# A change to a kernel

A Trainium2 kernel in Tile. Each change is traced through the code before it is run; then its result is given, and at the end why.

## The inputs

From the reference program:

~~~python
D_MODEL = 1024
BATCH = 1
SEQ = 512
DEPTH = 1
GRID_W = 64
CTX_LEN = 256
EPS = 1e-6
N_MOD = 6
SSD_EXPAND = 2
D_SSD = SSD_EXPAND * D_MODEL
SSD_HEADDIM = 64
SSD_HEADS = D_SSD // SSD_HEADDIM
SSD_GROUPS = 4
SSD_HPG = SSD_HEADS // SSD_GROUPS
SSD_STATE = 128
SSD_CONV = 3
SSD_CHUNK = 128
D_BC = SSD_GROUPS * SSD_STATE
D_XBC = D_SSD + 2 * D_BC
DT_MIN = 1e-3
DT_MAX = 1e-1
ATT_HEADS = 16
ATT_KV_HEADS = 4
ATT_GROUP = ATT_HEADS // ATT_KV_HEADS
ATT_HEADDIM = 64
WINDOW = 128
ATT_BLOCK = 128
D_Q = ATT_HEADS * ATT_HEADDIM
D_KV = ATT_KV_HEADS * ATT_HEADDIM
ROPE_BASE = 10000.0
D_FF = 2816
FFN_CONV = 3
N_BRANCH = 2
Z0 = 0
XBC0 = Z0 + D_SSD
DT0 = XBC0 + D_XBC
Q0 = DT0 + 2 * SSD_HEADS
K0 = Q0 + D_Q
V0 = K0 + D_KV
G0 = V0 + D_KV
D_IN = G0 + N_BRANCH * D_MODEL
kernel_name = 'hybrid_ssd_swa_convffn_dit_block'
_drawn_inputs = setup_inputs
def setup_inputs(seed: int = 0) -> dict:
    key = jax.random.key(seed)
    ks = jax.random.split(key, 24)
    f32 = jnp.float32
    def nrm(k, shape, scale):
        return jax.random.normal(k, shape, f32) * scale
    dt0 = jnp.exp(jax.random.uniform(ks[10], (DEPTH, 2, SSD_HEADS), f32,
                                     math.log(DT_MIN), math.log(DT_MAX)))
    return {
        'x': nrm(ks[0], (BATCH, SEQ, D_MODEL), 1.0),
        'c': nrm(ks[1], (BATCH, D_MODEL), 1.0),
        'ctx': nrm(ks[2], (BATCH, CTX_LEN, D_MODEL), 1.0),
        'c_ctx': nrm(ks[3], (D_MODEL,), 1.0),
        'w_mod': nrm(ks[4], (DEPTH, D_MODEL, N_MOD * D_MODEL), 0.5 * D_MODEL ** -0.5),
        'b_mod': nrm(ks[5], (DEPTH, N_MOD * D_MODEL), 0.01),
        'norm1_g': 1.0 + nrm(ks[6], (DEPTH, D_MODEL), 0.05),
        'norm2_g': 1.0 + nrm(ks[7], (DEPTH, D_MODEL), 0.05),
        'w_in': nrm(ks[8], (DEPTH, D_MODEL, D_IN), D_MODEL ** -0.5),
        'ssd_conv_w': nrm(ks[9], (DEPTH, SSD_CONV, D_XBC), SSD_CONV ** -0.5),
        'ssd_conv_b': nrm(ks[11], (DEPTH, D_XBC), 0.01),
        'ssd_dt_bias': dt0 + jnp.log(-jnp.expm1(-dt0)),
        'ssd_a_log': jnp.log(jax.random.uniform(ks[12], (DEPTH, 2, SSD_HEADS), f32, 1.0, 16.0)),
        'ssd_d': 1.0 + nrm(ks[13], (DEPTH, SSD_HEADS), 0.1),
        'ssd_norm_g': 1.0 + nrm(ks[14], (DEPTH, D_SSD), 0.05),
        'w_o_ssd': nrm(ks[15], (DEPTH, D_SSD, D_MODEL), D_SSD ** -0.5),
        'w_o_att': nrm(ks[16], (DEPTH, D_Q, D_MODEL), D_Q ** -0.5),
        'att_sink': nrm(ks[17], (DEPTH, ATT_HEADS), 0.5),
        'w_out': nrm(ks[18], (DEPTH, D_MODEL, D_MODEL), D_MODEL ** -0.5),
        'w_up': nrm(ks[19], (DEPTH, D_MODEL, 2 * D_FF), D_MODEL ** -0.5),
        'ffn_conv_w': nrm(ks[20], (DEPTH, FFN_CONV, 2 * D_FF), FFN_CONV ** -0.5),
        'ffn_conv_b': nrm(ks[21], (DEPTH, 2 * D_FF), 0.01),
        'w_down': nrm(ks[22], (DEPTH, D_FF, D_MODEL), D_FF ** -0.5),
        'final_g': 1.0 + nrm(ks[23], (D_MODEL,), 0.05),
    }
def setup_inputs(seed=0):
    import zlib
    import numpy as np
    out = dict(_drawn_inputs(seed))
    spreads = {}
    factors = {'ctx': 3.87,
     'b_mod': 5.243,
     'norm1_g': 4.355,
     'norm2_g': 3.575,
     'ssd_conv_b': 23.441,
     'ssd_d': 55.552,
     'ssd_norm_g': 6.632,
     'att_sink': 8.0,
     'ffn_conv_b': 8.0}
    for name, (base, spread) in spreads.items():
        noise = np.random.default_rng([zlib.crc32(name.encode()), seed]).standard_normal(out[name].shape)
        drawn = base * np.exp(spread * noise) if base else spread * noise
        out[name] = __import__('jax').numpy.asarray(drawn.astype(out[name].dtype))
    for name, factor in factors.items():
        out[name] = (out[name] * factor).astype(out[name].dtype)
    return out
~~~

## The kernel

This version passes the check below. Parts that the changes do not touch are left out, as marked.

~~~python
from contextlib import ExitStack
import numpy as np
import concourse.bass as bass
import concourse.tile as tile
from concourse import bacc, bass_utils, mybir
from concourse._compat import with_exitstack
F32 = mybir.dt.float32
F32R = mybir.dt.float32r
U8 = mybir.dt.uint8
AF = mybir.ActivationFunctionType
ALU = mybir.AluOpType
AX = mybir.AxisListType
PSUM = bass.MemoryType.PSUM
DRAM = bass.MemoryType.DRAM
P = 128
D = 1024
L = 512
LC = 256
KT = D // P
EPS = 1e-6
NFF = 22
NEG = -1e30
V_BMOD = 0
V_N1 = 48
V_N2 = 56
V_FG = 64
V_SG = 72
V_CW = 88
V_CB = 160
V_FW = 184
V_FB = 316
NV = 360
def raw(ap):
    return ap.bitcast(F32)
# ... lines 35 to 64 left out
):
    nc = tc.nc
    V, S, G, T = nc.vector, nc.scalar, nc.gpsimd, nc.tensor
    cpool = ctx.enter_context(tc.tile_pool(name="cpool", bufs=1))
    wpool = ctx.enter_context(tc.tile_pool(name="wpool", bufs=2))
    hpool = ctx.enter_context(tc.tile_pool(name="hpool", bufs=1))
    tpool = ctx.enter_context(tc.tile_pool(name="tpool", bufs=2))
    dpool = ctx.enter_context(tc.tile_pool(name="dpool", bufs=1, space=DRAM))
    banks_ = {}
    def psum_pools(**sizes):
        if banks_:
            banks_["s"].close()
        s = banks_["s"] = ExitStack()
        for name, (n, w) in sizes.items():
            pool = s.enter_context(tc.tile_pool(name="p" + name, bufs=n, space=PSUM, reuse_waits="tile"))
            banks_[name] = pool, w
    def bank(name):
        pool, w = banks_[name]
        return pool.tile([P, 512 * w], F32, tag=name, name=name)
    psum_pools(acc=(3, 1), mis=(5, 1))
    ctx.callback(lambda: banks_["s"].close())
    def dump(name, ap):
        if dbg is not None and name in dbg:
            nc.sync.dma_start(dbg[name], ap)
    def accb():
        return bank("acc")
    def misb():
        return bank("mis")
    TMP = {"ta": 3, "tb": 2, "tc": 2, "te": 2, "tm": 1}
    def tmp(tag):
        return tpool.tile([P, 512], F32, tag=tag, name=tag, bufs=TMP[tag])
# ... lines 96 to 110 left out
    for i in range(24):
        src["x", i] = wx[i], 1024
    for i in range(2 * NFF):
        src["up", i] = wup[i], 1024
    def load_raw(key):
        a, n = src[key]
        r = wpool.tile([P, 1024], F32, tag="raw", name="wraw", bufs=3)
        nc.sync.dma_start(r[:, :n], a)
        return r, n
    def split(r, n, hi, lo):
        S.copy(hi[:, :n], r[:, :n])
        V.tensor_tensor(lo[:, :n], r[:, :n], raw(hi[:, :n]), ALU.subtract)
    def load(key):
        r, n = load_raw(key)
        if key[0] == "m":
            return r
        hi = wpool.tile([P, 1024], F32R, tag="whi", name="whi", bufs=2)
        lo = wpool.tile([P, 1024], F32R, tag="wlo", name="wlo", bufs=2)
        split(r, n, hi, lo)
        return hi, lo
    def run(prog, ahead=1):
        seq = [k for keys, _ in prog for k in keys]
        have, nload, nuse = {}, 0, 0
        for keys, fn in prog:
            nuse += len(keys)
            while nload < min(nuse + ahead, len(seq)):
                have[seq[nload]] = load(seq[nload])
                nload += 1
            fn(*[have.pop(k) for k in keys])
    def weave(a, b):
        r, n, m = [], len(a), len(b)
        for i in range(n):
            r.append(a[i])
            r += b[i * m // n : (i + 1) * m // n]
        return r
    BETWEEN = []
    def gemm(targets, w, nk=KT, m=P, k0=0, first=True, last=True, ks=None):
        hi, lo = w
        for k in range(nk) if ks is None else ks:
            wh, wl = hi[:, k * m : (k + 1) * m], lo[:, k * m : (k + 1) * m]
            a, b = first and k == 0, last and k == nk - 1
            for ps, xh, xl in targets:
                T.matmul(ps, wh, xh[:, k0 + k, :], start=a, stop=False)
                T.matmul(ps, wh, xl[:, k0 + k, :], start=False, stop=False)
            for ps, xh, xl in targets:
                T.matmul(ps, wl, xh[:, k0 + k, :], start=False, stop=b)
            if BETWEEN and k % 3 == 1:
                BETWEEN.pop(0)()
    ident = cpool.tile([P, P], F32, name="ident")
    vec = cpool.tile([P, NV], F32, name="vec")
    ccs = cpool.tile([P, KT, 2], F32, name="ccs")
    bcs = cpool.tile([P, 48], F32, name="bcs")
    nsink = cpool.tile([P, 16], F32, name="nsink")
    dtv = cpool.tile([64, 2], F32, name="dtv")
    sel = cpool.tile([P, P], U8, name="sel")
    ones = cpool.tile([P, P], F32, name="ones")
    rmsc = cpool.tile([P, 2], F32, name="rmsc")
    phalf = cpool.tile([P, 4], F32, name="phalf")
    csil = cpool.tile([P, KT, 2], F32, name="csil")
    half = cpool.tile([P, NV - V_CW], F32, name="half")
    a1 = cpool.tile([P, KT, 2], F32, name="a1")
    s1 = cpool.tile([P, KT, 2], F32, name="s1")
    bp1 = cpool.tile([P, KT], F32, name="bp1")
    mod2 = cpool.tile([P, 32], F32, name="mod2")
    ta_d = dpool.tile([8, P, L], F32, name="ta_d")
    ts_d = dpool.tile([8, P, L], F32, name="ts_d")
    zs_d = dpool.tile([16, P, L], F32, name="zs_d")
    ao_d = dpool.tile([8, P, L], F32, name="ao_d")
    yz_d = dpool.tile([16, P, L], F32, name="yz_d")
    cs_d = dpool.tile([64, L], F32, name="cs_d")
    tt_d = dpool.tile([64, 4], F32, name="tt_d")
    def col(base, i):
        return vec[:, base + i : base + i + 1]
    def hcol(base, i):
        return half[:, base - V_CW + i : base - V_CW + i + 1]
    def rms_sums(ps, part, nblk, c, first, last):
        for i in range(nblk):
            T.matmul(
                ps[:, i : i + 1], part[:, i * P : (i + 1) * P], rmsc[:, c : c + 1],
                start=first and i == 0, stop=last, skip_group_check=True,
            )
    def rms_root(ps, nblk, eps):
        rs = cpool.tile([P, 4], F32, tag="rs", name="rs", bufs=2)
        ms = cpool.tile([P, 4], F32, tag="ms", name="ms", bufs=2)
        V.tensor_scalar_add(ms[:, :nblk], ps[:, :nblk], eps)
        G.tensor_tensor(rs[:, :nblk], ms[:, :nblk], phalf[:, :nblk], ALU.pow)
        return rs
    def rms_spread(rs, nblk, late=False):
        pb = misb()
        for i in range(nblk):
            m = T.transpose(pb[:, i * P : (i + 1) * P], rs[:, i : i + 1].to_broadcast([P, P]), ident)
            if i == 0 and late:
                tc.keep_in_program_order(m)
        return pb
    def rms_finish(ps, nblk, eps):
        return rms_spread(rms_root(ps, nblk, eps), nblk)
    def rms_sums_of(parts, nblk, c, eps):
        ps = misb()
        for n, part in enumerate(parts):
            rms_sums(ps, part, nblk, c, n == 0, n == len(parts) - 1)
        return rms_root(ps, nblk, eps)
    def rms_scale(parts, nblk, c, eps):
        return rms_spread(rms_sums_of(parts, nblk, c, eps), nblk)
    def in_sbuf(pb, nblk, name):
        full = hpool.tile([P, nblk * P], F32, tag="rbc%d" % nblk, name=name)
        S.copy(full, pb[:, : nblk * P])
        return full
    hlh = hpool.tile([P, KT, L], F32R, tag="hlh", name="hlh")
    hll = hpool.tile([P, KT, L], F32R, tag="hll", name="hll")
    hch = hpool.tile([P, KT, LC], F32R, tag="hch", name="hch")
    hcl = hpool.tile([P, KT, LC], F32R, tag="hcl", name="hcl")
    LAT = lambda ps: (ps[:, :L], hlh, hll)
    CTX = lambda ps: (ps[:, :LC], hch, hcl)
    ssq = hpool.tile([P, L], F32, name="ssq")
    apool = ExitStack()
    ap = apool.enter_context(tc.tile_pool(name="apool", bufs=1))
    cosb = ap.tile([P, L], F32, name="cosb")
    sinb = ap.tile([P, L], F32, name="sinb")
    winm = ap.tile([P, 896], F32, name="winm")
    banks_first = {}
    with tc.tile_pool(name="spool", bufs=1) as sp:
        xs_ = sp.tile([P, KT, L], F32, name="xsb")
        xc_ = sp.tile([P, KT, LC], F32, name="xcb")
        csil32 = sp.tile([P, KT, 32], F32, name="csil32")
        sel2 = sp.tile([P, 2], F32, name="sel2")
        def load_mod(i):
            t = sp.tile([P, 4, 256], F32, tag="wm", name="wm", bufs=5)
            nc.sync.dma_start(t, wm1[i].rearrange("p (k c) -> p k c", k=4))
            return t
        def load_w0(j):
            r = sp.tile([P, 640], F32, tag="w0", name="w0", bufs=3)
            nc.sync.dma_start(r, w0[j])
            return r
# ... lines 244 to 256 left out
        V.memset(ones, 1.0)
        S.activation(csil, ccs, AF.Tanh, scale=0.5)
        V.scalar_tensor_tensor(csil, csil, 1.0, ccs, ALU.add, ALU.mult)
        V.tensor_scalar_mul(csil, csil, 0.5)
# ... lines 261 to 263 left out
        V.tensor_scalar_add(bp1, vec[:, V_BMOD + 8 : V_BMOD + 16], 1.0)
        pmod, pkc, pq0 = accb(), accb(), accb()
        def mod(j):
            for u in range(2):
                i = 2 * j + u
                w = mod_raw.pop(i) if i in mod_raw else load_mod(i)
                for k in range(4):
                    z = slice(32 * k, 32 * k + 32)
                    T.matmul(pmod[z, 0:256], csil32[:, 4 * u + k, :], w[:, k, :], start=u == 0, stop=u == 1)
            row = tmp("tm")[:, :256]
            S.copy(row, pmod[:, 0:256])
            for i in range(2):
                T.matmul(pmod[:, 256 + 2 * i : 258 + 2 * i], row[:, i * P : (i + 1) * P], sel2, start=True, stop=True)
            V.tensor_scalar(s1[:, j, :], pmod[:, 256:258], col(V_BMOD, j), None, ALU.add)
            V.tensor_scalar(a1[:, j, :], pmod[:, 258:260], bp1[:, j : j + 1], col(V_N1, j), ALU.add, ALU.mult)
        def rms_in(x_, q, n, name):
            for k in range(KT):
                if k == 0:
                    S.activation(q, x_[:, k, :], AF.Square)
                else:
                    sq = tmp(("ta", "tb")[k % 2])[:, :n]
                    S.activation(sq, x_[:, k, :], AF.Square)
                    V.tensor_tensor(q, q, sq, ALU.add)
            return in_sbuf(rms_scale([q], n // P, 0, EPS), n // P, name)
        r_l = rms_in(xs_, ssq, L, "r_l")
        mod(0)
        r_c = rms_in(xc_, tmp("te")[:, :LC], LC, "r_c")
        pk = [misb(), misb()]
        pv = [misb(), misb(), misb()]
        W0 = {}
        def norm(j):
            hi = sp.tile([P, 640], F32R, tag="w0h", name="w0h", bufs=2)
            lo = sp.tile([P, 640], F32R, tag="w0l", name="w0l", bufs=2)
            for i, (x_, r_, hh, hl) in enumerate(((xs_, r_l, hlh, hll), (xc_, r_c, hch, hcl))):
                a, s = a1[:, j, i : i + 1], s1[:, j, i : i + 1]
                xr = x_[:, j, :]
                V.scalar_tensor_tensor(xr, xr, a, r_, ALU.mult, ALU.mult)
                S.activation(hh[:, j, :], xr, AF.Identity, bias=s)
                V.scalar_tensor_tensor(hl[:, j, :], xr, s, raw(hh[:, j, :]), ALU.add, ALU.subtract)
                if i == 0:
                    split(w0_raw.pop(j), 640, hi, lo)
            W0[j] = hi, lo
        def products(j):
            hi, lo = W0.pop(j)
            st, en = j == 0, j == KT - 1
            def stat(c, po, hh, hl, st, en, **kw):
                wh, wl = hi[:, c * P : (c + 1) * P], lo[:, c * P : (c + 1) * P]
                T.matmul(po, wh, hh[:, j, :], start=st, stop=False, **kw)
                T.matmul(po, wh, hl[:, j, :], start=False, stop=False, **kw)
                T.matmul(po, wl, hh[:, j, :], start=False, stop=en, **kw)
            def vals(t, hh, hl, c0):
                wh, wl = hi[:, 384:640], lo[:, 384:640]
                a, b = hh[:, j, c0 : c0 + P], hl[:, j, c0 : c0 + P]
                po = pv[t // 2][:, (t % 2) * 256 : (t % 2) * 256 + 256]
                T.matmul(po, a, wh, start=st and t % 2 == 0, stop=False, skip_group_check=True)
                T.matmul(po, a, wl, start=False, stop=False, skip_group_check=True)
                T.matmul(po, b, wh, start=False, stop=en, skip_group_check=True)
# ... lines 321 to 348 left out
    def z_step(i):
        def fn(w):
            ps = accb()
            gemm([LAT(ps)], w)
            t = tmp("tb")
            S.activation(t, ps, AF.Tanh, scale=0.5)
            o = tmp("te")
            V.scalar_tensor_tensor(o, t, 1.0, ps, ALU.add, ALU.mult)
            nc.sync.dma_start(zs_d[i], o)
        return [("z", i)], fn
    def g_step(i):
        def fn(w):
            ps = accb()
            gemm([LAT(ps)], w)
            t = tmp("tb")
            S.activation(t, ps, AF.Tanh, scale=0.5)
            nc.sync.dma_start((ts_d if i < 8 else ta_d)[i % 8], t)
        return [("g", i)], fn
# ... lines 367 to 369 left out
        def fn(r):
            if kk == 0:
                macc[0] = tmp("tm")
            acc = macc[0]
            for u in range(2):
                k = 2 * kk + u
                sc = csil[:, k, 0:1]
                if k == 0:
                    V.tensor_scalar_mul(acc, r[:, 0:512], sc)
                else:
                    V.scalar_tensor_tensor(acc, r[:, u * 512 : u * 512 + 512], sc, acc, ALU.mult, ALU.add)
            if kk == 3:
                ps = misb()
                for c in range(4):
                    T.matmul(ps[:, c : c + 1], acc[:, c * P : (c + 1) * P], ones[:, 0:1], start=True, stop=True)
                z = slice(4 * cg, 4 * cg + 4)
                V.tensor_tensor(mod2[:, z], ps[:, 0:4], vec[:, V_BMOD + 16 + 4 * cg : V_BMOD + 20 + 4 * cg], ALU.add)
        return [("m", i)], fn
    a2pool = ExitStack()
    a2p = a2pool.enter_context(tc.tile_pool(name="a2pool", bufs=1, reuse_waits="tile"))
    att_pool = ExitStack()
    att = att_pool.enter_context(tc.tile_pool(name="attpool", bufs=1, side="right")).tile([P, 8, L], F32, name="att")
    khi = a2p.tile([P, 4, 768], F32R, name="khi")
    klo = a2p.tile([P, 4, 768], F32R, name="klo")
    vst = a2p.tile([P, 6, 4, P], F32R, name="vst")
    def rope(ps, scale):
        sw = tmp("ta")
        for d, s in ((0, 32), (32, 0), (64, 96), (96, 64)):
            S.activation(sw[d : d + 32, :], ps[s : s + 32, :], AF.Copy, scale=scale)
        r = tmp("tb")
        V.scalar_tensor_tensor(r, ps, scale, cosb, ALU.mult, ALU.mult)
        V.tensor_tensor(sw, sw, sinb, ALU.mult)
        V.tensor_tensor(r, r, sw, ALU.add)
        return r
    def split_k(r, t, lo, hi):
        n = hi - lo
        for u in range(2):
            a, j = 64 * u, 2 * t + u
            for b in (0, 64):
                S.copy(khi[b : b + 64, j, lo:hi], r[a : a + 64, :n])
                V.tensor_tensor(klo[b : b + 64, j, lo:hi], r[a : a + 64, :n], raw(khi[b : b + 64, j, lo:hi]), ALU.subtract)
    def keys(t):
        split_k(rope(pk[t], -0.125), t, 0, L)
        rc = tmp("tc")
        S.activation(rc[:, :LC], pkc[:, t * LC : (t + 1) * LC], AF.Copy, scale=-0.125)
        split_k(rc, t, L, 768)
    Q = {}
    def q_split(ps, t):
        r = rope(ps, 1.0)
        for u in range(2):
            a, b = 64 * u, 64 - 64 * u
            q = a2p.tile([P, L], F32R, tag="q", name="q", bufs=7)
            S.copy(q[a : a + 64, :], r[a : a + 64, :])
            V.tensor_tensor(q[b : b + 64, :], r[a : a + 64, :], raw(q[a : a + 64, :]), ALU.subtract)
            Q[2 * t + u] = q
    def values(t):
        pv_ = pv[t // 2][:, (t % 2) * 256 : (t % 2) * 256 + 256].rearrange("p (h d) -> p h d", h=4)
        S.copy(vst[:, t, :, 0:64], pv_)
        V.tensor_tensor(vst[:, t, :, 64:128], pv_, raw(vst[:, t, :, 0:64]), ALU.subtract)
    def q_step(t):
        def fn(w):
            ps = accb()
            gemm([LAT(ps)], w)
            q_split(ps, t)
        return [("q", t)], fn
# ... lines 435 to 443 left out
    def block(j, b):
        k0, k1 = max(b - 1, 0) * P, min(b + 2, 4) * P
# ... lines 446 to 450 left out
        mneg = a2p.tile([P, 4], F32, tag="mneg", name="mneg", bufs=2)
        den = a2p.tile([P, 4], F32, tag="den", name="den", bufs=2)
        pts = []
        for i in range(4):
# ... lines 455 to 465 left out
            p = a2p.tile([P, 640], F32, tag="p", name="p", bufs=7)
# ... lines 467 to 473 left out
        es = a2p.tile([P, 4], F32, tag="es", name="es", bufs=2)
# ... lines 475 to 481 left out
        for c, t in enumerate(order):
# ... lines 483 to 485 left out
            pth = a2p.tile([P, L], F32R, tag="pth", name="pth", bufs=2)
            ptl = a2p.tile([P, L], F32R, tag="ptl", name="ptl", bufs=2)
# ... lines 488 to 499 left out
    F = {}
# ... lines 501 to 513 left out
    tabp = bpool.enter_context(tc.tile_pool(name="tabp", bufs=1, reuse_waits="tile"))
    TA = tabp.tile([P, 4, P], F32, name="TA")
    TB = tabp.tile([P, 4, P], F32, name="TB")
    TC = tabp.tile([P, 4, 64], F32, name="TC")
    eT = tabp.tile([P, 64, 4], F32, name="eT")
    epool = ExitStack()
    ep = epool.enter_context(tc.tile_pool(name="epool", bufs=1, reuse_waits="tile"))
    atth = ep.tile([P, 8, L], F32R, name="atth")
    attl = ep.tile([P, 8, L], F32R, name="attl")
    def dt_tables(w):
# ... lines 524 to 526 left out
        v = ep.tile(shp, F32, tag="d0", name="dv")
        e = ep.tile(shp, F32, tag="d1", name="de")
        u = ep.tile(shp, F32, tag="d2", name="du")
        u2 = ep.tile(shp, F32, tag="d3", name="du2")
        S.activation(v[:, :L], pl[:64, :L], AF.Identity, bias=dtv[:, 0:1])
        S.activation(v[:, L:], pc[:64, :LC], AF.Identity, bias=dtv[:, 0:1])
        nA = cpool.tile([64, 1], F32, name="nA")
# ... lines 534 to 536 left out
        S.activation(e, e, AF.Exp, scale=-1.0)
# ... lines 538 to 548 left out
        ln = ep.tile([64, L], F32, tag="d4", name="dln")
        V.tensor_scalar(ln, dt[:, :L], 2.0 ** -60, None, ALU.max)
        S.activation(ln, ln, AF.Ln)
        deep = ep.tile([64, L], U8, tag="d5", name="ddeep")
        V.tensor_scalar(deep, v[:, :L], -40.0, None, ALU.is_lt)
        V.copy_predicated(ln, deep, v[:, :L])
        la, cs = e, u
# ... lines 556 to 563 left out
        tt = cpool.tile([64, 6], F32, name="tt")
# ... lines 565 to 568 left out
        tb = cpool.tile([P, 256], F32, name="tb")
        nc.sync.dma_start(tb, tt_d.rearrange("a b -> (a b)").partition_broadcast(P))
        S.activation(eT.rearrange("p a b -> p (a b)"), tb, AF.Exp)
        sa = ep.tile([P, 768], F32, tag="d6", name="dsa")
        sb = ep.tile([P, L], F32, tag="d7", name="dsb")
# ... lines 574 to 587 left out
        ps = misb()
# ... lines 589 to 591 left out
        ps = misb()
# ... lines 593 to 595 left out
        ps = misb()
# ... lines 597 to 599 left out
    def att_split():
        for k in range(8):
            S.copy(atth[:, k, :], att[:, k, :])
            V.tensor_tensor(attl[:, k, :], att[:, k, :], raw(atth[:, k, :]), ALU.subtract)
    def oa_step(o):
        def fn(w):
            ps = accb()
            gemm([(ps, atth, attl)], w)
            t = tmp("te")
            S.copy(t, ps)
            nc.sync.dma_start(ao_d[o], t)
        return [("oa", o)], fn
# ... lines 612 to 615 left out
    bp = bpool.enter_context(tc.tile_pool(name="bpool", bufs=1, reuse_waits="tile"))
    def conv_half(ps, n, base_w, base_b, i, stride, o):
        S.activation(o[:, :n], ps[:, :n], AF.Identity, scale=hcol(base_w, stride + i), bias=hcol(base_b, i))
        V.scalar_tensor_tensor(o[:, 1:n], ps[:, 0 : n - 1], hcol(base_w, i), o[:, 1:n], ALU.mult, ALU.add)
        V.scalar_tensor_tensor(o[:, 0 : n - 1], ps[:, 1:n], hcol(base_w, 2 * stride + i), o[:, 0 : n - 1], ALU.mult, ALU.add)
    def conv_silu(ps, n, i, o):
        a = tmp("ta")
        conv_half(ps, n, V_CW, V_CB, i, 24, a)
        t = tmp("tb")
        S.activation(t[:, :n], a[:, :n], AF.Tanh)
        V.scalar_tensor_tensor(o[:, :n], t[:, :n], 1.0, a[:, :n], ALU.add, ALU.mult)
    def flat(a):
        return a.rearrange("p a b -> p (a b)")
    def h8(a):
        return a.rearrange("p (h d) -> p h d", h=8)
    def bc64(a):
        return a.unsqueeze(2).to_broadcast([P, 8, 64])
    GR = [{} for _ in range(4)]
    TURN = []
    def turn():
        for t, n, put in TURN:
            ps = misb()
            for c in range(n):
                T.transpose(ps[:, c * P : (c + 1) * P], t[:, c * P : (c + 1) * P], ident)
            put(ps)
        TURN.clear()
    def proj_steps(g):
        d = GR[g]
        def b_fn(w):
            d["xs"] = bp.tile([P, 4, 512], F32, tag="xs", name="xs", bufs=2)
            d["xsc"] = bp.tile([P, 2, 512], F32, tag="xsc", name="xsc", bufs=1)
            d["Bkc"] = bp.tile([P, 2, P], F32, tag="Bkc", name="Bkc", bufs=2)
            d["Bk"] = bp.tile([P, 4, P], F32, tag="Bk", name="Bk", bufs=2)
            d["BT"] = bp.tile([P, L], F32, tag="BT", name="BT", bufs=2)
# ... lines 650 to 658 left out
        def c_fn(w):
            d["CT"] = bp.tile([P, L], F32, tag="CT", name="CT", bufs=2)
            pl = accb()
            gemm([LAT(pl)], w)
            turn()
            conv_silu(pl, L, 20 + g, d["CT"])
# ... lines 665 to 686 left out
    def ssd_steps(g):
        d = GR[g]
        def weigh(x, c, w):
            xw = bp.tile([P, 512], F32, tag="xw", name="xw", bufs=2)
            V.tensor_tensor(h8(xw), h8(x[:, c, :]), bc64(w), ALU.mult)
            return xw
        def new_state(dr):
            return bp.tile([P, 512], F32, tag="st%d" % dr, name="st", bufs=4 if dr else 2)
        def weigh_in(dr, c):
            z0 = 32 * dr + 8 * g
            return weigh(d["xs"], c, TA[:, c, 64 + z0 : 72 + z0])
        def advance(s, dr, c, xw):
            z0 = 32 * dr + 8 * g
            ps = misb()
            T.matmul(ps, d["Bk"][:, c, :], xw, start=True, stop=True)
            n = new_state(dr)
            G.tensor_tensor(h8(n), h8(s), bc64(eT[:, z0 : z0 + 8, c]), ALU.mult)
            V.tensor_tensor(n, n, ps, ALU.add)
            return n
        def states():
            d["Sb"] = [None] * 4
            def weigh_ctx(dr):
                z = slice(32 * dr + 8 * g, 32 * dr + 8 * g + 8)
                d["xw"] = [weigh(d["xsc"], c, TC[:, c, z]) for c in range(2)]
            def sum_ctx(dr):
                ps = misb()
                for c in range(2):
                    T.matmul(ps, d["Bkc"][:, c, :], d["xw"][c], start=c == 0, stop=c == 1)
                n = new_state(dr)
                S.copy(n, ps)
                if dr:
                    d["Sb"][3] = n
                else:
                    d["Sf"] = n
            def first():
                turn()
                weigh_ctx(1)
            def second():
                sum_ctx(1)
                weigh_ctx(0)
            def third():
                sum_ctx(0)
                d["xw"] = weigh_in(1, 3)
            def back(c):
                d["Sb"][c - 1] = advance(d["Sb"][c], 1, c, d["xw"])
                if c > 1:
                    d["xw"] = weigh_in(1, c - 1)
            BETWEEN.extend([first, second, third] + [lambda c=c: back(c) for c in (3, 2, 1)])
            d["y"] = bp.tile([P, 4, 512], F32, tag="y", name="y", bufs=1)
        def chunk_in(c):
            fb = []
            for dr in range(2):
                f = bp.tile([P, 8, P], F32, tag="fb", name="fb", bufs=4)
# ... lines 740 to 742 left out
                nc.sync.dma_start(f, a)
                fb.append(f)
            cb = misb()
            tok = slice(c * P, (c + 1) * P)
            T.matmul(cb[:, :P], d["BT"][:, tok], d["CT"][:, tok], start=True, stop=True)
            cbd = bp.tile([P, 1], F32, tag="cbd", name="cbd", bufs=2)
            junk = bp.tile([P, P], F32, tag="junk", name="junk", bufs=1)
            V.tensor_tensor_reduce(
                junk, cb[:, :P], ident, op0=ALU.mult, op1=ALU.add, scale=1.0, scalar=0.0, accum_out=cbd
            )
            coef = bp.tile([P, 8], F32, tag="coef", name="coef", bufs=2)
            V.scalar_tensor_tensor(coef, TB[:, c, 96 + 8 * g : 104 + 8 * g], cbd, bcs[:, 8 * g : 8 * g + 8], ALU.mult, ALU.add)
            d["E"], d["coef"] = [], coef
            for q in range(2):
                E = bp.tile([P, 4, P], F32, tag="E", name="E", bufs=3)
                eb = misb()
                F4 = fb[0][:, 4 * q : 4 * q + 4, :]
                for u in range(4):
# ... lines 761 to 767 left out
                V.tensor_tensor(E, E, cb[:, :P].unsqueeze(1).to_broadcast([P, 4, P]), ALU.mult)
                d["E"].append(E)
        def chunk_out(c):
            xs, y, coef = d["xs"], d["y"], d["coef"]
            tok = slice(c * P, (c + 1) * P)
            parts = []
            for dr, s in ((0, d["Sf"]), (1, d["Sb"][c])):
                ps = misb()
                T.matmul(ps, d["CT"][:, tok], s, start=True, stop=True)
                z0 = 32 * dr + 8 * g
                t = tmp("te")
                V.tensor_tensor(h8(t), h8(ps), bc64(TB[:, c, z0 : z0 + 8]), ALU.mult)
                parts.append(t)
            yd = misb()
            for h in range(8):
                T.matmul(
                    yd[:, h * 64 : (h + 1) * 64], d["E"][h // 4][:, h % 4, :], xs[:, c, h * 64 : (h + 1) * 64],
                    start=True, stop=True,
                )
            dx = bp.tile([P, 512], F32, tag="tf", name="dx", bufs=1)
            G.tensor_tensor(h8(dx), h8(xs[:, c, :]), bc64(coef), ALU.mult)
            G.tensor_tensor(dx, dx, parts[1], ALU.add)
            G.tensor_tensor(dx, dx, parts[0], ALU.add)
            V.tensor_tensor(y[:, c, :], yd, dx, ALU.add)
            if c < 3:
                d["Sf"] = advance(d["Sf"], 0, c, weigh_in(0, c))
        def gate():
# ... lines 795 to 797 left out
            for ct in range(4):
                i = 4 * g + ct
                zt = bp.tile([P, L], F32, tag="zs", name="zs", bufs=2)
                nc.sync.dma_start(zt, zs_d[i])
                ps = misb()
                for c in range(4):
                    T.transpose(ps[:, c * P : (c + 1) * P], y[:, c, ct * P : (ct + 1) * P], ident)
                yz = bp.tile([P, 512], F32, tag="tg", name="yz", bufs=2)
                V.tensor_tensor(yz, ps, zt, ALU.mult)
                nc.sync.dma_start(yz_d[i], yz)
                if i == 0:
                    S.activation(ssq, yz, AF.Square)
                else:
                    sq = bp.tile([P, 512], F32, tag="th", name="sq", bufs=1)
                    S.activation(sq, yz, AF.Square)
                    G.tensor_tensor(ssq, ssq, sq, ALU.add)
        r = [([], states)]
        for c in range(4):
# ... lines 816 to 819 left out
    for g in range(4):
        s = ssd_steps(g)
        f = fill[n2 + g : n2 + 1 + g]
        b = proj_steps(g + 1) if g < 3 else fill[n2 + 4 : n3]
        m = msteps[2 * g : 2 * g + 2]
        prog += s[0:1] + f + b[0:1] + s[1:2] + m[0:1] + b[1:2]
        for c in range(4):
            prog += s[2 + 2 * c : 4 + 2 * c] if c < 3 else s[8:9]
            prog += b[2 + c : 3 + c]
            if c == 1:
# ... lines 830 to 834 left out
    cp = c1pool.enter_context(tc.tile_pool(name="c1pool", bufs=1, reuse_waits="tile"))
    ldt = [cp.tile([P, L], F32, name="ld%d" % i) for i in range(3)]
    yh, yl = [None] * 4, [None] * 4
    for i, n in ((0, "h"), (3, "h"), (0, "l"), (1, "h"), (1, "l"), (2, "h"), (2, "l"), (3, "l")):
        (yh if n == "h" else yl)[i] = cp.tile([P, 4, L], F32R, name="y%s%d" % (n, i))
    def y_split():
        for k in range(16):
            t = tmp("ta") if k < 4 else ldt[k % 3] if k % 6 < 3 else cp.tile([P, L], F32, tag="ld", name="ld", bufs=3)
            nc.sync.dma_start(t, yz_d[k])
            h, l = yh[k // 4][:, k % 4, :], yl[k // 4][:, k % 4, :]
            S.activation(h, t, AF.Copy, scale=col(V_SG, k))
            V.scalar_tensor_tensor(l, t, col(V_SG, k), raw(h), ALU.mult, ALU.subtract)
    mh = hpool.tile([P, 8, L], F32R, tag="hlh", name="mh")
    ml = hpool.tile([P, 8, L], F32R, tag="hll", name="ml")
    def os_step(o):
        def fn(w0, w1):
            ld = []
            for i, s in enumerate((ts_d, ta_d, ao_d)):
                t = ldt[i] if o % 2 else cp.tile([P, L], F32, tag="ld", name="ld", bufs=3)
                nc.sync.dma_start(t, s[o])
                ld.append(t)
            ts, ta, ao = ld
            if o > 1:
                gates(ts, ta, ao)
            ps = accb()
            for u in range(4):
                gemm([(ps, yh[u], yl[u])], (w0, w1)[u // 2], k0=-4 * (u % 2), first=u == 0, last=u == 3, ks=range(4 * (u % 2), 4 * (u % 2) + 4))
            if o == 0:
                rs = rms_sums_of([ssq], 4, 1, 4.0 * EPS)
                F["os"] = lambda: merge(ps, ts, ta, ao, o)
                F["rm"] = rs
                return
            if o == 1:
                F["rs"] = in_sbuf(rms_spread(F["rm"], 4, late=True), 4, "r_s")
                F["os"]()
            merge(ps, ts, ta, ao, o)
        def gates(ts, ta, ao):
            V.scalar_tensor_tensor(ao, ta, 1.0, ao, ALU.add, ALU.mult)
            V.scalar_tensor_tensor(ts, ts, 1.0, F["rs"], ALU.add, ALU.mult)
        def merge(ps, ts, ta, ao, o):
            if o < 2:
                gates(ts, ta, ao)
            u = tmp("tb")
            V.tensor_tensor(u, ps, ts, ALU.mult)
            V.tensor_tensor(u, u, ao, ALU.add)
            S.copy(mh[:, o, :], u)
            V.tensor_tensor(ml[:, o, :], u, raw(mh[:, o, :]), ALU.subtract)
            if o == 0:
                dump("merged", u)
        return [("os", 2 * o), ("os", 2 * o + 1)], fn
    x1 = [hpool.tile([P, 4, L], F32, tag=t, name="x1") for t in ("hch", "hcl")]
    q2 = hpool.tile([P, L], F32, name="q2")
    g1h = cpool.tile([P, 8], F32, name="g1h")
    a2 = cpool.tile([P, 8], F32, name="a2")
    def vectors():
        V.scalar_tensor_tensor(a2, mod2[:, 16:24], 1.0, vec[:, V_N2 : V_N2 + 8], ALU.add, ALU.mult)
    HL = L // 2
    HALF = [slice(0, HL), slice(HL, L)]
    def add_square(q, x, o):
        if o == 0:
            S.activation(q, x, AF.Square)
        else:
            sq = tmp("tc")
            S.activation(sq, x, AF.Square)
            V.tensor_tensor(q, q, sq, ALU.add)
    def half_gemm(ps, xh, xl, z, ws, split):
        n, nk = 0, sum(split)
        for (wh, wl), m in zip(ws, split):
            for k in range(m):
                c = slice(k * P, (k + 1) * P)
                h, l = xh[:, n, z], xl[:, n, z]
                T.matmul(ps[:, :HL], wh[:, c], h, start=n == 0, stop=False)
                T.matmul(ps[:, :HL], wh[:, c], l, start=False, stop=False)
                T.matmul(ps[:, :HL], wl[:, c], h, start=False, stop=n == nk - 1)
                n += 1
    def half_sums(pf, q, u):
        rms_sums(pf[:, 2 * u : 2 * u + 2], q[:, HALF[u]], 2, 0, u == 0, False)
    def half_norm(pf, parts, u):
        for n, x in enumerate(parts):
            sq = tmp("tc")[:, :HL]
            S.activation(sq, x, AF.Square)
            rms_sums(pf[:, 2 * u : 2 * u + 2], sq, 2, 0, False, n == len(parts) - 1)
        return rms_finish(pf[:, 2 * u : 2 * u + 2], 2, EPS)
    def out_step(o):
        def fn(w):
            xt = tmp("te")
            nc.sync.dma_start(xt, xT[o // 2, :, (o % 2) * L : (o % 2 + 1) * L])
            ps = accb()
            gemm([(ps, mh, ml)], w)
            if o == 0:
                V.tensor_scalar_mul(g1h, mod2[:, 0:8], 0.5)
            xo = x1[o // 4][:, o % 4, :]
            V.scalar_tensor_tensor(xo, ps, g1h[:, o : o + 1], xt, ALU.mult, ALU.add)
            add_square(q2, xo, o)
        return [("out", o)], fn
    def out_last(w6, w7):
        xt = [tmp("te") for _ in range(2)]
        for i in range(2):
            nc.sync.dma_start(xt[i], xT[3, :, i * L : (i + 1) * L])
        F["pf"] = misb()
        F["r2"] = []
        for u, z in enumerate(HALF):
            for i, w in enumerate((w6, w7)):
                ps = accb()
                half_gemm(ps, mh, ml, z, [w], [8])
                if i == 0:
                    half_sums(F["pf"], q2, u)
                V.scalar_tensor_tensor(x1[1][:, 2 + i, z], ps[:, :HL], g1h[:, 6 + i : 7 + i], xt[i][:, z], ALU.mult, ALU.add)
            F["r2"].append(half_norm(F["pf"], [x1[1][:, 2 + i, z] for i in range(2)], u))
    h2h = hpool.tile([P, KT, L], F32R, tag="hlh", name="h2h")
    h2l = hpool.tile([P, KT, L], F32R, tag="hll", name="h2l")
    def norm2_k(k, u):
        a, s, z = a2[:, k : k + 1], mod2[:, 8 + k : 9 + k], HALF[u]
        xr = tmp("tb")[:, :HL]
        V.scalar_tensor_tensor(xr, x1[k // 4][:, k % 4, z], a, F["r2"][u][:, :HL], ALU.mult, ALU.mult)
        S.activation(h2h[:, k, z], xr, AF.Identity, bias=s)
        V.scalar_tensor_tensor(h2l[:, k, z], xr, s, raw(h2h[:, k, z]), ALU.add, ALU.subtract)
    def close_c1():
        c1pool.close()
        c2pool = ctx.enter_context(tc.tile_pool(name="c2pool", bufs=1, reuse_waits="tile"))
        F["h"] = c2pool.tile([P, NFF, L], F32R, name="fh")
        F["l"] = c2pool.tile([P, NFF, L], F32R, name="fl")
    def up_first(pa, pb, t):
        a = tmp("ta")
        conv_half(pa, L, V_FW, V_FB, t, 44, a)
        th = tmp("tb")
        S.activation(th, a, AF.Tanh)
        V.scalar_tensor_tensor(a, th, 1.0, a, ALU.add, ALU.mult)
        return a
    def up_second(a, pb, t):
        b = tmp("tc")
        i = NFF + t
        S.activation(b, pb, AF.Identity, scale=col(V_FW, 44 + i), bias=col(V_FB, i))
        V.scalar_tensor_tensor(b[:, 1:], pb[:, :-1], col(V_FW, i), b[:, 1:], ALU.mult, ALU.add)
        V.scalar_tensor_tensor(b[:, :-1], pb[:, 1:], col(V_FW, 88 + i), b[:, :-1], ALU.mult, ALU.add)
        V.tensor_tensor(a, a, b, ALU.mult)
        S.copy(F["h"][:, t, :], a)
        V.tensor_tensor(F["l"][:, t, :], a, raw(F["h"][:, t, :]), ALU.subtract)
    def up_step(t):
        def fn(wa, wb):
            pa, pb = accb(), accb()
            if t == 0:
                for u, z in enumerate(HALF):
                    for k in range(KT):
                        norm2_k(k, u)
                        for ps, (wh, wl) in ((pa, wa), (pb, wb)):
                            c, st, en = slice(k * P, (k + 1) * P), u == 0 and k == 0, k == KT - 1
                            kw = dict(skip_group_check=True)
                            T.matmul(ps[:, z], wh[:, c], h2h[:, k, z], start=st, stop=False, **kw)
                            T.matmul(ps[:, z], wh[:, c], h2l[:, k, z], start=False, stop=False, **kw)
                            T.matmul(ps[:, z], wl[:, c], h2h[:, k, z], start=False, stop=en, **kw)
                a = up_first(pa, pb, t)
            else:
                gemm([(pa, h2h, h2l)], wa)
                a = up_first(pa, pb, t)
                gemm([(pb, h2h, h2l)], wb)
            up_second(a, pb, t)
        return [("up", t), ("up", NFF + t)], fn
    q3 = hpool.tile([P, L], F32, tag="q2", name="q3")
    def down_step(o):
        def fn(*w):
            ps = accb()
            for i, n in ((0, 8), (1, 8), (2, 6)):
                gemm([(ps, F["h"], F["l"])], w[i], nk=n, k0=8 * i, first=i == 0, last=i == 2)
            xo = x1[o // 4][:, o % 4, :]
            V.scalar_tensor_tensor(xo, ps, mod2[:, 24 + o : 25 + o], xo, ALU.mult, ALU.add)
            add_square(q3, xo, o)
        return [("dn", 3 * o + i) for i in range(3)], fn
    def down_last(*w):
        pf = misb()
        for u in range(2):
            half_sums(pf, q3, u)
        scaled = {}
        for i, c in enumerate((5, 6)):
            scaled[c] = tmp("te")[:, :HL]
            S.activation(scaled[c], x1[1][:, c % 4, HALF[1]], AF.Copy, scale=col(V_FG, c))
        for u, z in enumerate(HALF):
            ps = accb()
            half_gemm(ps, F["h"], F["l"], z, w, [8, 8, 6])
            xo = x1[1][:, 3, z]
            V.scalar_tensor_tensor(xo, ps[:, :HL], mod2[:, 31:32], xo, ALU.mult, ALU.add)
            r3 = half_norm(pf, [xo], u)
            if u:
                r3s = tmp("tc")[:, :HL]
                S.copy(r3s, r3[:, :HL])
            for cs in ((0, 1), (2, 3), (4,), (5, 6), (7,)):
                t = tmp("ta").rearrange("p (a b) -> p a b", a=2)
                for v, c in enumerate(cs):
                    if u and c in scaled:
                        G.tensor_tensor(t[:, v, :], scaled[c], r3s, ALU.mult)
                    else:
                        V.scalar_tensor_tensor(
                            t[:, v, :], x1[c // 4][:, c % 4, z], col(V_FG, c), r3[:, :HL], ALU.mult, ALU.mult
                        )
                n = len(cs)
                nc.sync.dma_start(out[cs[0] * P : (cs[0] + n) * P, z].rearrange("(a p) t -> p a t", a=n), t[:, :n, :])
    run(
        [([], y_split)]
        + fill[n3:]
        + [os_step(o) for o in range(2)]
        + weave([os_step(o) for o in range(2, 8)], msteps[8:18])
        + weave([out_step(o) for o in range(6)], msteps[18:24])
        + [([], vectors)]
        + [([("out", 6), ("out", 7)], out_last), ([], close_c1)]
        + weave([up_step(t) for t in range(NFF)], msteps[24:])
        + [down_step(o) for o in range(7)]
        + [([("dn", 21 + i) for i in range(3)], down_last)]
    )
def _cols(w, cols):
    n = len(cols) // P
    k = w.shape[0] // P
    return np.ascontiguousarray(w[:, cols].reshape(k, P, n, P).transpose(2, 1, 0, 3).reshape(n, P, k * P))
def _per_channel(v):
    return v.reshape(-1, P).T
# ... lines 1049 to 1051 left out
):
# ... lines 1053 to 1057 left out
    q0 = dt0 + 64
    k0, v0, g0 = q0 + 1024, q0 + 1280, q0 + 1536
    half = np.r_[0:16, 32:48, 16:32, 48:64]
    perm = lambda base, heads: np.concatenate([base + 64 * h + half for h in range(heads)])
    A = np.arange
    d = {}
    d["xT"] = ca(x[0].T.reshape(4, 2, P, L).transpose(0, 2, 1, 3).reshape(4, P, 2 * L))
    d["ctxT"] = ca(ctx[0].T.reshape(2, 4, P, LC).transpose(0, 2, 1, 3).reshape(2, P, 4 * LC))
    d["cc"] = ca(np.stack([c[0], c_ctx], 1).reshape(KT, P, 2).transpose(1, 0, 2))
    cw, fw = f(ssd_conv_w)[0], f(ffn_conv_w)[0]
    d["vecs"] = ca(
# ... lines 1069 to 1078 left out
    d["bc"] = ca(np.concatenate([f(ssd_d)[0], f(att_sink)[0]]))
    d["wm1"] = ca(w_mod[:, :2048].reshape(2, 4, P, 2, KT, P).transpose(4, 0, 2, 1, 3, 5).reshape(16, P, 1024))
    d["wm2"] = ca(w_mod[:, 2048:].reshape(4, 2, P, 8, 512).transpose(3, 0, 2, 1, 4).reshape(8, 4, P, 1024))
    d["wq"] = _cols(w_in, perm(q0, 16))
    d["w0"] = ca(w_in[:, np.r_[perm(k0, 4), perm(q0, 2), v0:g0]].reshape(KT, P, 640))
    d["wdt"] = ca(w_in[:, dt0:q0].reshape(KT, P, 64).transpose(1, 0, 2).reshape(P, 512))
    d["wx"] = _cols(w_in, A(xbc0, dt0))
    d["wz"] = _cols(w_in, A(z0, xbc0))
# ... lines 1087 to 1089 left out
    d["wout"] = _cols(w_out, A(1024))
    d["wup"] = _cols(w_up, A(2 * NFF * P))
    d["wdn"] = _cols(w_down, A(1024))
    d["ident_d"] = np.eye(P, dtype=np.float32)
# ... lines 1094 to 1097 left out
    d["cos_d"] = ca(np.tile(cos, (4, 1)))
    d["sin_d"] = ca(np.tile(np.concatenate([-sin, sin]), (2, 1)))
# ... lines 1100 to 1105 left out
def kernel(**inputs):
    arrays = pack(**inputs)
    nc = bacc.Bacc("TRN2", target_bir_lowering=False, num_devices=1)
    aps = {k: nc.dram_tensor(k, a.shape, mybir.dt.from_np(a.dtype), kind="ExternalInput").ap() for k, a in arrays.items()}
    out = nc.dram_tensor("out", (D, L), F32, kind="ExternalOutput").ap()
    with tile.TileContext(nc) as tc:
        tile_hybrid_layer(tc, out=out, **aps)
    nc.finalize()
    res = bass_utils.run_bass_kernel_spmd(nc, [arrays], core_ids=[0])
    return np.ascontiguousarray(res.results[0]["out"].T)[None]
~~~

## The check

Each version is built for the chip and then run in the instruction-level simulator with its race detector on. The run must end, and the outputs must be finite and agree with the reference within bounds. A version can fail by a data race, a semaphore race, a deadlock, NaN or inf, wrong values, a read of memory that it has not written, or a refusal by the build. The simulator fills memory that was never written with NaN and refuses most reads of bytes that still belong to an earlier tile. Tile gives a tile its slot at its first write; tiles of one tag take their slots in the order in which the code first writes them, while other ready work may be reordered; a deadlock over slots is found when the kernel is built.

## Change 1, to the kernel above

~~~diff
--- before.py
+++ after.py
@@ -897,7 +897,7 @@
             sq = tmp("tc")
             S.activation(sq, x, AF.Square)
             V.tensor_tensor(q, q, sq, ALU.add)
-    def half_gemm(ps, xh, xl, z, ws, split):
+    def half_gemm(ps, xh, xl, z, ws, split, after={}):
         n, nk = 0, sum(split)
         for (wh, wl), m in zip(ws, split):
             for k in range(m):
@@ -906,15 +906,21 @@
                 T.matmul(ps[:, :HL], wh[:, c], h, start=n == 0, stop=False)
                 T.matmul(ps[:, :HL], wh[:, c], l, start=False, stop=False)
                 T.matmul(ps[:, :HL], wl[:, c], h, start=False, stop=n == nk - 1)
+                if n in after:
+                    after[n]()
                 n += 1
     def half_sums(pf, q, u):
         rms_sums(pf[:, 2 * u : 2 * u + 2], q[:, HALF[u]], 2, 0, u == 0, False)
-    def half_norm(pf, parts, u):
-        for n, x in enumerate(parts):
-            sq = tmp("tc")[:, :HL]
-            S.activation(sq, x, AF.Square)
-            rms_sums(pf[:, 2 * u : 2 * u + 2], sq, 2, 0, False, n == len(parts) - 1)
-        return rms_finish(pf[:, 2 * u : 2 * u + 2], 2, EPS)
+    def half_squares(parts):
+        r = []
+        for x in parts:
+            r.append(tmp("tc")[:, :HL])
+            S.activation(r[-1], x, AF.Square)
+        return r
+    def half_root(pf, sqs, u):
+        for n, sq in enumerate(sqs):
+            rms_sums(pf[:, 2 * u : 2 * u + 2], sq, 2, 0, False, n == len(sqs) - 1)
+        return rms_root(pf[:, 2 * u : 2 * u + 2], 2, EPS)
     def out_step(o):
         def fn(w):
             xt = tmp("te")
@@ -931,16 +937,23 @@
         xt = [tmp("te") for _ in range(2)]
         for i in range(2):
             nc.sync.dma_start(xt[i], xT[3, :, i * L : (i + 1) * L])
-        F["pf"] = misb()
+        pf = F["pf"] = misb()
         F["r2"] = []
-        for u, z in enumerate(HALF):
-            for i, w in enumerate((w6, w7)):
-                ps = accb()
-                half_gemm(ps, mh, ml, z, [w], [8])
-                if i == 0:
-                    half_sums(F["pf"], q2, u)
-                V.scalar_tensor_tensor(x1[1][:, 2 + i, z], ps[:, :HL], g1h[:, 6 + i : 7 + i], xt[i][:, z], ALU.mult, ALU.add)
-            F["r2"].append(half_norm(F["pf"], [x1[1][:, 2 + i, z] for i in range(2)], u))
+        def root():
+            F["rs2"] = half_root(pf, F["sq2"], 0)
+        def spread():
+            F["r2"].append(rms_spread(F["rs2"], 2))
+        if True:
+            for u, z in enumerate(HALF):
+                for i, w in enumerate((w6, w7)):
+                    ps = accb()
+                    half_gemm(ps, mh, ml, z, [w], [8], {} if u == 0 else {1: spread} if i else {4: root})
+                    if i == 0:
+                        half_sums(pf, q2, u)
+                    V.scalar_tensor_tensor(
+                        x1[1][:, 2 + i, z], ps[:, :HL], g1h[:, 6 + i : 7 + i], xt[i][:, z], ALU.mult, ALU.add
+                    )
+                F["sq2"] = half_squares([x1[1][:, 2 + i, z] for i in range(2)])
     h2h = hpool.tile([P, KT, L], F32R, tag="hlh", name="h2h")
     h2l = hpool.tile([P, KT, L], F32R, tag="hll", name="h2l")
     def norm2_k(k, u):
@@ -974,15 +987,20 @@
         def fn(wa, wb):
             pa, pb = accb(), accb()
             if t == 0:
-                for u, z in enumerate(HALF):
-                    for k in range(KT):
-                        norm2_k(k, u)
-                        for ps, (wh, wl) in ((pa, wa), (pb, wb)):
-                            c, st, en = slice(k * P, (k + 1) * P), u == 0 and k == 0, k == KT - 1
-                            kw = dict(skip_group_check=True)
-                            T.matmul(ps[:, z], wh[:, c], h2h[:, k, z], start=st, stop=False, **kw)
-                            T.matmul(ps[:, z], wh[:, c], h2l[:, k, z], start=False, stop=False, **kw)
-                            T.matmul(ps[:, z], wl[:, c], h2h[:, k, z], start=False, stop=en, **kw)
+                if True:
+                    for u, z in enumerate(HALF):
+                        for k in range(KT):
+                            norm2_k(k, u)
+                            if u == 0 and k == 3:
+                                F["rs2"] = half_root(F["pf"], F["sq2"], 1)
+                            if u == 0 and k == 5:
+                                F["r2"].append(rms_spread(F["rs2"], 2))
+                            for ps, (wh, wl) in ((pa, wa), (pb, wb)):
+                                c, st, en = slice(k * P, (k + 1) * P), u == 0 and k == 0, k == KT - 1
+                                kw = dict(skip_group_check=True)
+                                T.matmul(ps[:, z], wh[:, c], h2h[:, k, z], start=st, stop=False, **kw)
+                                T.matmul(ps[:, z], wh[:, c], h2l[:, k, z], start=False, stop=False, **kw)
+                                T.matmul(ps[:, z], wl[:, c], h2h[:, k, z], start=False, stop=en, **kw)
                 a = up_first(pa, pb, t)
             else:
                 gemm([(pa, h2h, h2l)], wa)
@@ -1004,16 +1022,9 @@
         pf = misb()
         for u in range(2):
             half_sums(pf, q3, u)
-        scaled = {}
-        for i, c in enumerate((5, 6)):
-            scaled[c] = tmp("te")[:, :HL]
-            S.activation(scaled[c], x1[1][:, c % 4, HALF[1]], AF.Copy, scale=col(V_FG, c))
-        for u, z in enumerate(HALF):
-            ps = accb()
-            half_gemm(ps, F["h"], F["l"], z, w, [8, 8, 6])
-            xo = x1[1][:, 3, z]
-            V.scalar_tensor_tensor(xo, ps[:, :HL], mod2[:, 31:32], xo, ALU.mult, ALU.add)
-            r3 = half_norm(pf, [xo], u)
+        scaled, r = {}, {}
+        def finish(u, r3):
+            z = HALF[u]
             if u:
                 r3s = tmp("tc")[:, :HL]
                 S.copy(r3s, r3[:, :HL])
@@ -1028,6 +1039,22 @@
                         )
                 n = len(cs)
                 nc.sync.dma_start(out[cs[0] * P : (cs[0] + n) * P, z].rearrange("(a p) t -> p a t", a=n), t[:, :n, :])
+        def root():
+            r["s"] = half_root(pf, r["sq"], 0)
+        def spread():
+            finish(0, rms_spread(r["s"], 2))
+        for i, c in enumerate((5, 6)):
+            scaled[c] = tmp("te")[:, :HL]
+            S.activation(scaled[c], x1[1][:, c % 4, HALF[1]], AF.Copy, scale=col(V_FG, c))
+        with tc.manual_schedule(engines={mybir.EngineType.PE}):
+            for u, z in enumerate(HALF):
+                ps = accb()
+                half_gemm(ps, F["h"], F["l"], z, w, [8, 8, 6], {5: root, 11: spread} if u else {})
+                xo = x1[1][:, 3, z]
+                V.scalar_tensor_tensor(xo, ps[:, :HL], mod2[:, 31:32], xo, ALU.mult, ALU.add)
+                r["sq"] = half_squares([xo])
+            r["s"] = half_root(pf, r["sq"], 1)
+            finish(1, rms_spread(r["s"], 2))
     run(
         [([], y_split)]
         + fill[n3:]
~~~

### Trace

1. Hunks in order.
 - `half_gemm` gains `after={}`, callbacks run after product index `n`.
 - `half_norm` becomes `half_squares` (tag "tc", ScalarE) and `half_root` (matmuls into pf, then `rms_root`).
 - `out_last`: half 0's root moves after n=4 of (u=1, i=0) and its spread after n=1 of (u=1, i=1). Half 1's squares stay in `F["sq2"]`.
 - `up_step(0)`: half 1's root at k=3 and spread at k=5 of u=0.
 - `down_last`: output code becomes `finish(u, r3)`. Half 0's root and spread run at n=5 and n=11 of the second `half_gemm`. Both gemms sit inside `tc.manual_schedule(engines={mybir.EngineType.PE})`.

2. `out_last` names. At (1,0), n=4, `root` reads `F["sq2"]`, which u=0 assigned at the end of its trip; u=1 reassigns it only after both its gemms. At (1,1), n=1, `spread` reads `F["rs2"]` set one gemm earlier. With split [8], n runs 0..7, so keys 4 and 1 both fire. Then `F["r2"]` holds one entry, used by `norm2_k(k, 0)`; entry 1 arrives at k=5 of u=0, before `norm2_k(0, 1)`. Every name is bound before its use.

3. Accumulation in pf. `half_sums(pf, q2, 0)` starts with `start=True` on column 0 and clears the bank's bits; column 1 overwrites. `half_root(..., 0)` adds to columns 0:2. `half_sums(pf, q2, 1)` has no start, finds columns 2:4 clear, and overwrites. `half_root(..., 1)` then adds there. The Trainium skill's PSUM page states this rule: one first matmul clears, and later groups in disjoint columns overwrite clear bits. VectorE's read of columns 0:2 still falls before PE's writes to columns 2:4 in the same bank; Tile serialises two engines on one bank of a tile.

4. Slots of "tc" (2). Half 0's two squares fill both, and the root at (1,0) frees them. Half 1's two squares stay until k=3 of `up_step(0)`. In between, `norm2_k` uses "tb" and `up_first` uses "ta" and "tb"; the next "tc" is in `up_second`, after k=3. No cycle. In `down_last`, half 0's square is freed by `root`, half 1's takes the other slot, and `r3s` takes the freed one.

5. PSUM slots. "mis" has 5 as printed: pf and two spreads make 3. "acc" has 3: each half takes one. The "rs" and "ms" tiles have 2 slots each and two live roots at most.

6. `finish(0)` at n=11 reads `x1[1][:, 3, HALF[0]]`, written by `V.scalar_tensor_tensor(xo, ps[:, :HL], ...)` at the end of trip u=0. `r["sq"]` at n=5 is still half 0's. GpSimd reads `scaled[c]` and `r3s`, both SBUF. Operands are legal.

7. Does pinning PE to written order in `down_last` remove a freedom that the kernel needs? The weights arrive as `[("dn", 21 + i) for i in range(3)]`, so three pairs, loaded by `load`:
 `hi = wpool.tile([P, 1024], F32R, tag="whi", name="whi", bufs=2)` and likewise "wlo" with `bufs=2`.
 Three pairs share two slots. Call them w0, w1 and w2: w2's `hi` is first written by `S.copy(hi[:, :n], r[:, :n])` only when w0's slot is released.

8. When is w0 released? A slot comes free after all accessors of its tile. The reads of w0 are:
 - u=0: `half_gemm(..., [8, 8, 6], {})`, n=0..7;
 - u=1: the same call with callbacks, again n=0..7 over w0.
 The reads of w2 are n=16..21 of u=0, and n=16..21 of u=1. In written PE order the sequence is u0:w0, u0:w1, u0:w2, u1:w0, u1:w1, u1:w2.

9. Before the change the same tiles were read in the same written order, so why did that build? There PE was not pinned, and ready work may be reordered. With u=0 stuck at n=16, u=1's products 0..7 on w0 were ready: their accumulator is another "acc" bank and `F["h"]`, `F["l"]` were complete. Issuing them releases w0, w2 loads, and u=0 resumes. That freedom is what let three pairs pass through two slots across two passes.

10. Under the pin, the chain is: u0 n=16 needs w2's split; the split needs the slot of w0; that release needs u1 n=0..7 on w0; those are later than u0 n=16 on the pinned PE. A cycle. Does another slot help? w1 is in the same state: its last reads are u1 n=8..15. The preceding step's pairs are already spent, so the two slots hold w0 and w1. With 21 and 22 in the two slots, 23 cannot enter; `ahead=1` adds nothing after the last key. The three "raw" slots do not matter, since the products read `wh` and `wl`.

11. Elsewhere: ordinary `down_step` reads w0, w1, w2 once each, so it streams through two slots. `out_last` has two pairs, which fit, and it is under `if True:`, not a pin. `up_step(0)` also has two. Only `down_last` combines three pairs, two passes and a pin. The meaning of `manual_schedule` is read from its name and its engine set, namely PE in code order. No printed line widens "whi" or "wlo" for the last step.

12. Weighing. Values, accumulation and temporaries trace clean. The cycle in step 10 holds on every schedule that keeps PE in written order, and slot cycles surface at build. The remaining doubt is whether the context manager pins as its name says. The forecast is a deadlock over the weight slots in `down_last`.

Verdict before the run: it deadlocks (chance of passing: 12 in 100).

### Result

The version deadlocked.

~~~text
DeadlockException: Deadlock detected!
Tile whi_11163 (needed by I-11165, InstTensorCopy from kernel.py::121) is waiting for a slot of tag 'whi' (without tag= or offset=, a tile's tag is its name) of pool 'wpool' (bufs=2); all of that tag's slots are held by whi_11080, whi_11157.
If the tiles on a line above must be live at the same time, raise bufs= for their tag or give some of them another tag.
  line 1138, in kernel: with tile.TileContext(nc) as tc:
~~~

## Trying a fix

Step 10 found this fault. In the message, `whi_11080` and `whi_11157` are likely the pairs of keys 21 and 22, and `whi_11163` that of key 23. Pinned PE reads all three pairs twice, so a third place for "whi" and "wlo" is needed; the dead `h2h` and `h2l` slots supply one.

~~~diff
--- before.py
+++ after.py
@@ -125,6 +125,10 @@
         if key[0] == "m":
             return r
-        hi = wpool.tile([P, 1024], F32R, tag="whi", name="whi", bufs=2)
-        lo = wpool.tile([P, 1024], F32R, tag="wlo", name="wlo", bufs=2)
+        if key == ("dn", 23):
+            hi = hpool.tile([P, KT, L], F32R, tag="hlh", name="whi").rearrange("p a b -> p (a b)")
+            lo = hpool.tile([P, KT, L], F32R, tag="hll", name="wlo").rearrange("p a b -> p (a b)")
+        else:
+            hi = wpool.tile([P, 1024], F32R, tag="whi", name="whi", bufs=2)
+            lo = wpool.tile([P, 1024], F32R, tag="wlo", name="wlo", bufs=2)
         split(r, n, hi, lo)
         return hi, lo
~~~

Keys 21 and 22 keep the two slots of each weight tag, and key 23 waits only for the up steps' last reads of `h2h` and `h2l`, all before the pinned block. The shapes equal those of the tags, so no SBUF is added, and the flattened view has 4096 columns for at most 1024. The remaining risk is a second wait that this deadlock hid behind the pin; the temporaries and PSUM slots trace clean. Chance of passing: 87 in 100.

The patched version passed the check.

The run confirms that a place for the third pair outside `whi` and `wlo` ends the deadlock, and it showed no hidden second wait; the patched version was not run on a chip. The patch cures the fault for the check and keeps the pin. "a third place for "whi" and "wlo" is needed" is too strong: finishing w0 in both halves before w2 would also free a slot. The patch takes the idle `hlh` and `hll` slots instead.

## Why change 1 failed

The deciding rule: with `bufs=2`, a third tile's first write waits until every access to an earlier holder is done, and under the pin w0's last reads come after the first read of w2. The rule comes from the printed `bufs=2` and the message's slot line. In the passing kernel the same two passes stood unpinned, so u1's w0 products could likely run ahead and free a slot; no run shows that order.

On a chip. The build stops while the instructions are being ordered, so no program exists and nothing reaches a chip.

The trace in hindsight. The forecast was right. Step 10 decided it, resting on steps 7 and 8. Step 5 is false for `out_last`: "acc has 3: each half takes one". There `accb()` sits inside `for i, w in enumerate((w6, w7))`, so each half takes two, four in all; one per half holds only in `down_last`. Nothing in the verdict hung on it.

Step 10's pinned order was read from the name `manual_schedule`; the deadlock supports it, and the patched version passes with that pin kept. Step 9's account of how the unpinned kernel escaped remains an inference; the order it took was not shown. The trace named no second fault, and the patched version showed none.

To carry over. When a change pins an engine to code order, check each tag that the pinned instructions read: if two passes revisit more tiles than `bufs` allows, the second pass's reads hold slots that the first pass still waits for. Raising `bufs` where SBUF has room, giving the extra tile a slot that is already dead, or finishing one tile in both passes before the first use of the tile that must take its slot, removes the cycle.
